# A change to a kernel

A Trainium2 kernel in Tile. Each change is traced through the code before it is run; then its result is given, and at the end why.

## The inputs

From the reference program:

~~~python
D_MODEL = 1024
BATCH = 1
SEQ = 256
DEPTH = 2
FOX_HEADS = 8
FOX_HEAD_DIM = 64
FOX_WIDTH = FOX_HEADS * FOX_HEAD_DIM
MLA_HEADS = 8
MLA_NOPE_DIM = 64
MLA_ROPE_DIM = 32
MLA_V_DIM = 64
MLA_WIDTH = MLA_HEADS * MLA_V_DIM
D_MIX = FOX_WIDTH + MLA_WIDTH
Q_LORA_RANK = 256
KV_LORA_RANK = 128
ROPE_THETA = 10000.0
IN_WIDTH = 3 * FOX_WIDTH + FOX_HEADS + Q_LORA_RANK + KV_LORA_RANK + MLA_ROPE_DIM
Q_BLOCK = 128
N_GROUPS = 8
EXPERTS_PER_GROUP = 4
N_EXPERTS = N_GROUPS * EXPERTS_PER_GROUP
TOP_K_IN_GROUP = 2
D_EXPERT = 256
EXPERT_BLOCK = 128
NORM_EPS = 1e-6
MIX_WIDTH = D_MODEL // 2
RET_HEAD_DIM = 128
RET_HEADS = MIX_WIDTH // RET_HEAD_DIM
RET_CHUNK = 128
ROPE_BASE = 10000.0
RWKV_HEAD_DIM = 64
RWKV_HEADS = MIX_WIDTH // RWKV_HEAD_DIM
DECAY_LORA = 64
AAA_LORA = 64
GATE_LORA = 128
CONV_WIDTH = 3
N_BRANCHES = 3
RET_COLS = 4 * MIX_WIDTH
RWKV_COLS = 3 * MIX_WIDTH + DECAY_LORA + AAA_LORA + GATE_LORA
CONV_COLS = 3 * MIX_WIDTH
N_GROUPS_2 = 4
TOP_K = 2
def setup_inputs(seed=0):
    out = dict(first_inputs(seed))
    for name, value in second_inputs(seed + 1).items():
        if name != "x":
            out[name + "_2"] = value
    return out
def setup_inputs(seed=0):
    import zlib
    import numpy as np
    out = dict(_drawn_inputs(seed))
    spreads = {}
    factors = {'q_norm': 2.889,
     'norm1_g_2': 3.206,
     'norm2_g_2': 3.994,
     'final_norm_g_2': 8.601,
     'b_ada_2': 2.672,
     'b_gate_2': 8.0,
     'ret_gn_g_2': 8.0,
     'rwkv_k_k_2': 17.804,
     'rwkv_gn_g_2': 29.979,
     'b_router_group_2': 22.755,
     'b_router_expert_2': 7.081}
    for name, (base, spread) in spreads.items():
        noise = np.random.default_rng([zlib.crc32(name.encode()), seed]).standard_normal(out[name].shape)
        drawn = base * np.exp(spread * noise) if base else spread * noise
        out[name] = __import__('jax').numpy.asarray(drawn.astype(out[name].dtype))
    for name, factor in factors.items():
        out[name] = (out[name] * factor).astype(out[name].dtype)
    return out
~~~

## The kernel

This version passes the check below. Parts that the changes do not touch are left out, as marked.

~~~python
import math
from contextlib import ExitStack, contextmanager, nullcontext
import numpy as np
import concourse.bass as bass
import concourse.tile as tile
from concourse import mybir
from concourse.bass import ds
F32 = mybir.dt.float32
BF = mybir.dt.bfloat16
F32R = mybir.dt.float32r
I32 = mybir.dt.int32
AF = mybir.ActivationFunctionType
OP = mybir.AluOpType
# ... lines 14 to 34 left out
P2, NP2 = _cols([("norm1", 8), ("norm2", 8), ("mu", 14)])
M2, NM2 = _cols([("b_gate", 24), ("ret_gn", 4), ("w0", 4),
                 ("a0", 4), ("k_k", 4), ("k_a", 4), ("r_k", 4), ("gn", 4), ("conv", 12), ("router", 8 * 36),
# ... lines 38 to 40 left out
C2, NC2 = _cols([("msn", 128), ("msk", 128), ("msl", 64), ("b1t", 64), ("b1l", 64), ("eye", 64), ("lev", 320),
                 ("sel2", 2), ("blk1", 128)])
# ... lines 43 to 56 left out
def consts2():
# ... lines 58 to 61 left out
    return fill(C2, NC2, dict(msn=np.concatenate([r < c, -1.0 * (r <= c)], 1), msk=np.concatenate([r < c, r <= c], 1),
                              msl=c < r, b1t=(r % 2 == 0) & (c == r + 1), b1l=(r % 2 == 1) & (c == r - 1), eye=r == c,
                              lev=np.concatenate(lev, 1), sel2=blk[:, ::64], blk1=blk))
# ... lines 65 to 99 left out
    def tile(self, shape, dt=F32, name=None):
        n, size = int(np.prod(shape[1:])), 2 if dt == BF else 1
        v = self.block[:shape[0], self.used:self.used + -(-n // size)]
        self.used += -(-n // size)
        if dt == BF:
            v = v.bitcast(BF)[:, :n]
        names = "abc"[:len(shape) - 1]
        return v.rearrange(f"p ({' '.join(names)}) -> p {' '.join(names)}", **dict(zip(names, shape[1:])))
class Stream:
# ... lines 109 to 111 left out
        self.pools, self.live, self.held = {}, {}, []
# ... lines 113 to 117 left out
    def pump(self):
        while self.next < len(self.seq):
            rings, parts = self.seq[self.next]
            ring = next((r for r in rings if r in self.pools and self.live[r] < self.pools[r][1]), None)
            if ring is None:
                return
            t = self.pools[ring][0].tile([128, 4096], F32, tag="w" + ring, name="w" + ring)
            for dst, src in parts:
                with self.tc.issue_after(self.last.ins) if self.last is not None else nullcontext():
                    self.last = self.engine.dma_start(dst(t), src)
# ... lines 128 to 135 left out
    def done(self, n=1):
        for _ in range(n):
# ... lines 138 to 140 left out
class Kernel:
# ... lines 142 to 146 left out
        self.offset = {}
# ... lines 148 to 179 left out
    def split(self, pool, src, shape, tags=("wh", "wl"), pool_every=0):
# ... lines 181 to 184 left out
        with self.after_norm():
            nc.scalar.copy(hv, src)
# ... lines 187 to 192 left out
        mm = self.nc.tensor.matmul
        mm(p, lhsT=lhs[0], rhs=rhs[0], start=first, stop=False)
        mm(p, lhsT=lhs[0], rhs=rhs[1], start=False, stop=False)
        self.last_mm = mm(p, lhsT=lhs[1], rhs=rhs[0], start=False, stop=last)
    def warm(self, p, n):
        rhs = self.ident_bf[:, None, :].to_broadcast([128, p.shape[1] // 128, 128])
        for _ in range(n):
# ... lines 200 to 214 left out
    def tok_units(self, pool, psum, w, n, x):
        ps = [psum.tile([128, n], F32, name="ptok", tag="mm") for _ in range(2)]
        for kk in range(4):
            ws = self.split(pool, w[:, 2 * kk:2 * kk + 2, :n], (2, 512)) if n == 512 else self.split_n(pool, w, kk, n)
            for j in range(2):
                k = 2 * kk + j
# ... lines 221 to 223 left out
            if kk < 3:
                yield
        return ps
    def split_n(self, pool, w, kk, n):
        nc = self.nc
        hi = pool.tile([128, 2, 512], F32R, name="wh", tag="wh", bufs=self.wbufs)
        lo = pool.tile([128, 2, 512], F32R, name="wl", tag="wl", bufs=self.wbufs)
        src = w[:, 2 * kk:2 * kk + 2, :n]
        with self.after_norm():
            nc.scalar.copy(hi[:, :, :n], src)
            nc.vector.tensor_tensor(lo[:, :, :n], src, hi[:, :, :n].bitcast(F32), op=OP.subtract)
        return hi, lo
    def split_slot(self, flat, src):
        nc = self.nc
        hi, lo = (flat(n, F32R).rearrange("p (c s) -> p c s", c=4) for n in ("xh", "xl"))
        nc.scalar.copy(hi, src)
        nc.vector.tensor_tensor(lo, src, hi.bitcast(F32), op=OP.subtract)
        return [(hi[:, c], lo[:, c]) for c in range(4)]
    def out_proj(self, pool, psum, work, mg, gate_row, part, tag="t5", bufs=4):
        for c in range(2):
            w = self.st.get().rearrange("p (k c) -> p k c", k=8)
            units = self.tok_units(pool, psum, w, 512, mg)
            for kk in range(3):
                next(units)
                if c and kk == 1:
# ... lines 249 to 275 left out
    def route_start(self, sb, psum, tag, wr, npart, bufs=1):
        self.rt = dict(wr=wr, n=wr.shape[2], ss=sb.tile([128, npart, 2], F32, name="rss"), part=0, npart=npart,
                       lt=psum.tile([128, 2, wr.shape[2]], F32, name="lt", tag=tag, bufs=bufs))
    def route_part(self, psum, tag, bufs, xT, junk, k0, nk):
# ... lines 280 to 284 left out
        for kk in range(0, nk, 2):
            p = psum.tile([128, 2, 2, 128], F32, name="pT", tag=tag, bufs=bufs)
            for i in range(2):
                for t in range(2):
                    k = k0 + kk + i
                    nc.tensor.transpose(p[:, i, t], self.H[:, t, 128 * k:128 * k + 128], self.ident)
            dst = xT[:, 256 * kk:256 * kk + 512]
            if kk % 4 == 0:
                nc.vector.tensor_copy(dst, p.rearrange("p i t s -> p (i t s)"))
            else:
                nc.scalar.copy(dst, p.rearrange("p i t s -> p (i t s)"))
            for i in range(2):
                for t in range(2):
                    k, o = k0 + kk + i, 256 * (kk + i) + 128 * t
                    self.last_lt = nc.tensor.matmul(rt["lt"][:, t], lhsT=xT[:, o:o + 128], rhs=rt["wr"][:, k], start=k == 0 and t == 0,
                                     stop=k == 7, skip_group_check=True)
    def route_end(self, sb, row):
# ... lines 302 to 306 left out
        L = self.logits[:, :, :rt["n"]]
        nc.vector.tensor_tensor(L, rt["lt"], self.rstd[:, :, None].to_broadcast([128, 2, rt["n"]]), op=OP.mult)
        if row is not None:
            nc.vector.tensor_tensor(L, L, row[:, None, :].to_broadcast([128, 2, rt["n"]]), op=OP.add)
    def normed(self, sb, work, psum, flat, hold, gain, shift=None):
        nc = self.nc
        scaled = [flat("scaled"), flat("scaled")]
        r = self.row_rstd(sb, scaled)
        for c in range(2):
            cc = slice(512 * c, 512 * c + 512)
            nc.scalar.activation(scaled[0][:, cc], self.H[:, 0, cc], AF.Copy, scale=r[:, 0:1])
            self.norm_diag = nc.vector.tensor_scalar(scaled[1][:, cc], self.H[:, 1, cc], r[:, 1:2], None, op0=OP.mult)
        hs = hold.tile([128, 4, 4, 256], F32R, name="hT", tag="w" + self.hold)
        self.warm(psum[0].tile([128, 512], F32, name="pwarm", tag="mm"), 10)
        hi, lo = (hs[:, 0], hs[:, 2]), (hs[:, 1], hs[:, 3])
        out = []
        for kk in range(4):
            p = psum[kk % len(psum)].tile([128, 2, 2, 128], F32, name="pT", tag="mm")
            for i in range(2):
                for t in range(2):
                    k = 2 * kk + i
                    nc.tensor.transpose(p[:, i, t], scaled[t][:, 128 * k:128 * k + 128], self.ident)
            for i in range(2):
                k = 2 * kk + i
                h, l = hi[k // 4][:, k % 4], lo[k // 4][:, k % 4]
                src, g = p[:, i].rearrange("p t s -> p (t s)"), gain[:, k:k + 1]
                if shift is None:
                    self.norm_act = nc.scalar.activation(h, src, AF.Copy, scale=g)
                    self.norm_dve = nc.vector.scalar_tensor_tensor(l, src, g, h.bitcast(F32), op0=OP.mult, op1=OP.subtract)
# ... lines 336 to 342 stand in the diff
                        nc.vector.tensor_scalar(f, src, g, b, op0=OP.mult, op1=OP.add)
                    nc.vector.tensor_tensor(l, f, h.bitcast(F32), op=OP.subtract)
                out.append((h, l))
        return out
    def hold_slots(self, rings, n):
        for _ in range(n):
            self.st.add(rings, [])
    def add_moe_loads(self, blk, l, rings):
        gu, dn = self.a[f"gu{blk}_{l}"], self.a[f"dn{blk}_{l}"]
        whole = lambda t: t
        if blk == 1:
            for p in range(NE // 2):
                if p == MID[blk]:
                    self.hold_slots(rings, 2)
                if p == NE // 2 - 1:
                    rings = rings.replace("b", "")
                for ab in range(2):
                    w = 1024 if p == NE // 2 - 1 and ab else 4096
                    self.st.add(rings, [(lambda t, o=o, w=w: t[:, o:o + w], gu[2 * p + ab, :, o:o + w])
                                        for o in range(0, 4096, w)])
                cut = 2 if p == NE // 2 - 1 else 1
                self.st.add(rings, [(lambda t, o=o, w=w: t[:, o:o + w], dn[e, :, i * w:(i + 1) * w])
                                    for w in [2048 // cut] for a, e in enumerate((2 * p, 2 * p + 1)) for i in range(cut)
                                    for o in [2048 * a + i * w]])
        else:
            for e in range(NE):
                if e == MID[blk]:
                    self.hold_slots(rings, 3)
                if e == NE - 1:
# ... lines 372 to 384 left out
        self.offset[name] = o
# ... lines 386 to 392 left out
    def rotary_tables(self, work, blk, name, n, out):
# ... lines 394 to 399 left out
        ang = work.tile([128, 2, n], F32, name="ang", tag="t5", bufs=3)
        for t in range(2):
            nc.vector.tensor_scalar(ang[:, t], inv[:, o:o + n], pf[:, t:t + 1], None, op0=OP.mult)
        k = work.tile([128, 2, n], F32, name="turns", tag="t5", bufs=3)
# ... lines 404 to 415 left out
    def rotate(self, pool, dst, x1, x2, cos, sin, shape, tag, bufs):
# ... lines 417 to 421 left out
        for d, u, v, op in ((dst[0], x1, x2, OP.subtract), (dst[1], x2, x1, OP.add)):
# ... lines 423 to 426 left out
    def add_mixer2_loads(self, l, rings):
        self.add_tiles(f"wm2_{l}", [n for _, _, n in mixer2_tiles()], rings)
# ... lines 429 to 436 left out
    def ada(self, sc, z, bias, mod, work, psum):
# ... lines 438 to 447 left out
        part = work.tile([128, 512], F32, name="adapart", tag="t5", bufs=3)
        nc.scalar.copy(part, pa)
# ... lines 450 to 454 left out
    def row_of(self, psum, dst, col, tag="mm"):
        nc = self.nc
        for c in range(2):
# ... lines 458 to 462 left out
            nc.scalar.copy(dst[:, 512 * c:512 * c + 512], p.rearrange("p a b -> p (a b)"))
    def mixer2(self, l, prm, mod, cs, nslot, hold, spare, spare_ring, late_ring, gs2, row):
        nc, tc = self.nc, self.tc
        norm1, mu = (prm[:, P2[n][0]:sum(P2[n])] for n in ("norm1", "mu"))
        cos, sin = cs
        with ExitStack() as ctx:
# ... lines 469 to 471 left out
            sb = ctx.enter_context(tc.tile_pool(name="m2", bufs=1, reuse_waits="tile"))
            work = ctx.enter_context(tc.tile_pool(name="m2w", bufs=2, reuse_waits="tile"))
            psum = ctx.enter_context(tc.tile_pool(name="m2p", bufs=4, space=PSUM, reuse_waits="tile"))
            flat = lambda name, dt=F32, tag="s": (eslots if tag == "s" else slots).tile([128, 1024], dt, name=name, tag=tag,
                                                                                        bufs=nslot[tag])
            dflat = lambda name, dt=F32: flat(name, dt, "d")
            feat = lambda name, tag="s": flat(name, F32, tag).rearrange("p (c s) -> p c s", c=4)
            tokm = lambda name, tag="s": flat(name, F32, tag).rearrange("p (t d) -> p t d", t=2)
            t5 = lambda shape, name: work.tile(shape, F32, name=name, tag="t5", bufs=3)
            ch = lambda shape, name: psum.tile(shape, F32, name=name, tag="ch", bufs=2)
            par = sb.tile([128, NM2], F32, name="par")
            nc.scalar.dma_start(par, self.a["mix2"][l])
            pv = lambda name: par[:, M2[name][0]:M2[name][0] + M2[name][1]]
            xa, xb = (spare.tile([128, 4096], F32, name=n, tag="w" + spare_ring) for n in ("xa", "xb"))
            carve = Carve(xa).tile
            xslot = lambda i: xb[:, 1024 * i:1024 * i + 1024]
            xfeat = lambda i: xslot(i).rearrange("p (c s) -> p c s", c=4)
            cst = carve([128, NC2])
            nc.scalar.dma_start(cst, self.a["c2"])
            cv = lambda name: cst[:, C2[name][0]:C2[name][0] + C2[name][1]]
            smask = carve([128, 256])
            nc.gpsimd.memset(smask, 1.0)
            nc.gpsimd.memset(smask.rearrange("p (c s) -> p c s", s=64)[:, :, 0:1], 0.0)
            mu1 = sb.tile([128, 14], F32, name="mu1")
            nc.vector.tensor_scalar(mu1, mu, -1.0, 1.0, op0=OP.mult, op1=OP.add)
            gs = sb.tile([128, 8], F32, name="gs")
            nc.vector.scalar_tensor_tensor(gs, mod[:, 8:16], 1.0, norm1, op0=OP.add, op1=OP.mult)
            hT = self.normed(sb, work, [psum], flat, hold, gs, mod[:, 0:8])
            def next_w(n=512, k=8):
# ... lines 501 to 513 stand in the diff
                nc.vector.tensor_reduce(m, xv, axis=AX.X, op=OP.add)
                nc.vector.tensor_scalar(m, m, 1.0 / hd, None, op0=OP.mult)
                nc.vector.tensor_tensor(xv, xv, m[:, :, :, None].to_broadcast([128, 2, nh, hd]), op=OP.subtract)
                sq = tokm("hsq", tag)
                nc.scalar.activation(sq, x, AF.Square)
                va = work.tile([128, 2, nh], F32, name="hv", tag=f"hv{nh}")
                nc.vector.tensor_reduce(va, sq.rearrange("p t (h d) -> p t h d", h=nh), axis=AX.X, op=OP.add)
                nc.vector.tensor_scalar(va, va, 1.0 / hd, eps, op0=OP.mult, op1=OP.add)
                r = work.tile([128, 2, nh], F32, name="hr", tag=f"hr{nh}")
                self.rsqrt(work, r.rearrange("p t h -> p (t h)"), va.rearrange("p t h -> p (t h)"), 2 * nh)
                nc.vector.tensor_tensor(xv, xv, r[:, :, :, None].to_broadcast([128, 2, nh, hd]), op=OP.mult)
            mg = [feat("mg", "d"), feat("mg", "d")]
            def gates(br):
                gt = [feat("gt", "d"), feat("gt", "d")]
                for hc in range(2):
                    w = next_w()
                    for c in range(4):
                        b = pv("b_gate")[:, 8 * br + 4 * hc + c:8 * br + 4 * hc + c + 1]
                        nc.scalar.activation(gt[hc][:, c], fproj(w, c), AF.Sigmoid, bias=b)
                        if c == 3:
                            self.st.done()
                        yield
                return gt
            def branch(br, y, gt, first):
                ys = self.split_slot(dflat, y)
                w = next_w(1024, 4)
                for o2 in range(4):
                    ws = self.split(work, w[:, :, 256 * o2:256 * o2 + 256], (4, 256))
                    for i in range(2):
                        p = psum.tile([128, 256], F32, name="pbr", tag="mm")
                        for k in range(4):
                            self.mm3(p, [x[:, k, 128 * i:128 * i + 128] for x in ws], ys[k], k == 0, k == 3)
                        oc = 2 * o2 + i
                        g, m = gt[oc // 4][:, oc % 4], mg[oc // 4][:, oc % 4]
                        if first:
                            nc.vector.tensor_tensor(m, g, p, op=OP.mult)
                        else:
                            nc.vector.tensor_tensor(g, g, p, op=OP.mult)
                            nc.gpsimd.tensor_tensor(m, m, g, op=OP.add)
                    if o2 == 3:
                        self.st.done()
                    yield
            def dense():
                cv_ = feat("cv", "d")
                w = next_w()
                for c in range(4):
                    nc.scalar.copy(cv_[:, c], fproj(w, c))
                    yield
                self.st.done()
                w = next_w()
                for c in range(4):
                    nc.vector.tensor_tensor(cv_[:, c], cv_[:, c], fproj(w, c), op=OP.mult)
                    yield
                self.st.done()
                cvw = pv("conv").rearrange("p (i c) -> p i c", i=3)
                yc = feat("yc", "d")
# ... lines 570 to 576 stand in the diff
                    nc.vector.tensor_tensor(yc[:, c], yc[:, c], fproj(w, c), op=OP.mult)
                    yield
                self.st.done()
                gt = yield from gates(2)
                yield from branch(2, yc, gt, True)
                decay = feat("decay")
                nc.scalar.dma_start(decay, self.a["decay"].rearrange("p (h i) -> p h i", h=4))
                bc = lambda x, t: x[:, t:t + 1, :].to_broadcast([128, 4, 64])
                def rotated(name, ps):
                    dst = tokm(name)
                    for t, p in enumerate(ps):
                        p = p.rearrange("p (h d) -> p h d", h=4)
                        d = dst[:, t].rearrange("p (h d) -> p h d", h=4)
                        self.rotate(work, (d[:, :, :64], d[:, :, 64:]), p[:, :, :64], p[:, :, 64:], bc(cos, t), bc(sin, t),
                                    [4, 64], "t5", 3)
                    self.st.done()
                    return dst
                def flipped(name, src):
                    tr = feat(name)
                    for h in range(4):
                        p = ch([128, 256], "prt")
                        for t in range(2):
                            nc.tensor.transpose(p[:, 128 * t:128 * t + 128], src[:, t, 128 * h:128 * h + 128], self.ident)
                        nc.scalar.copy(tr[:, h], p)
                    return tr
                rq = rotated("rq", (yield from tproj(next_w())))
                yield
                rk = rotated("rk", (yield from tproj(next_w())))
                yield
                qT = flipped("rqT", rq)
                rv, rg = tokm("rv"), tokm("rg")
                for t, p in enumerate((yield from tproj(next_w()))):
                    nc.scalar.copy(rv[:, t], p)
# ... lines 610 to 619 left out
                def scores(h):
# ... lines 621 to 623 left out
                    sc = t5([128, 384], "rsc")
# ... lines 625 to 628 left out
                for h in range(4):
# ... lines 630 to 638 left out
                    nc.scalar.copy(ro[:, :, 128 * h:128 * h + 128], p)
# ... lines 640 to 643 left out
                yr = feat("yr", "t")
                for c in range(4):
# ... lines 646 to 648 left out
                    nc.vector.tensor_scalar(yr[:, c], p, pv("ret_gn")[:, c:c + 1], None, op0=OP.mult)
# ... lines 650 to 657 left out
            def fill(n):
                for _ in range(n):
# ... lines 660 to 662 left out
            wa = carve([128, 256])
# ... lines 664 to 669 left out
            def project(name, m0, tag="s"):
                dst = feat(name, tag)
                w = next_w()
                for c in range(4):
                    shifted(dst[:, c], w, c, m0 + c)
                self.st.done()
                return dst
            k_ = project("k", 4)
            wal = pv("wa_lora")
            lw, a_ = xfeat(2), feat("a")
            for c in range(4):
                cc = slice(128 * c, 128 * c + 128)
                p = ch([128, 256], "plw")
                nc.tensor.matmul(p, lhsT=wal[:64, cc], rhs=wa[:64], start=True, stop=True)
                nc.scalar.activation(lw[:, c], p, AF.Sigmoid, bias=pv("w0")[:, c:c + 1])
                p = ch([128, 256], "pla")
                nc.tensor.matmul(p, lhsT=wal[64:, cc], rhs=wa[64:], start=True, stop=True)
                nc.scalar.activation(a_[:, c], p, AF.Sigmoid, bias=pv("a0")[:, c:c + 1])
            wr = pv("router").rearrange("p (k c) -> p k c", k=8)
            with tc.issue_after(self.last_mm.ins):
                pw = ch([128, 36], "pshift")
                for k in range(8):
                    nc.tensor.matmul(pw, lhsT=mod[:, 24 + k:25 + k].to_broadcast([128, 128]), rhs=wr[:, k], start=k == 0,
                                     stop=k == 7)
                nc.vector.tensor_tensor(row, row, pw, op=OP.add)
                nc.vector.tensor_tensor(wr, wr, gs2[:, :, None].to_broadcast([128, 8, 36]), op=OP.mult)
            rate = -math.exp(-0.5)
            cum = feat("cum")
            for c in range(4):
                nc.vector.tensor_tensor_scan(cum[:, c], smask, lw[:, c], 0.0, op0=OP.mult, op1=OP.add)
            nc.vector.tensor_tensor(lw, cum, lw, op=OP.subtract)
# ... lines 701 to 707 stand in the diff
                for c in range(4):
                    nc.tensor.matmul(pn[:, t, 2 * c:2 * c + 2], lhsT=sq[:, c, 128 * t:128 * t + 128], rhs=cv("sel2"),
                                     start=True, stop=True)
            kn = carve([128, 2, 8])
            nc.vector.tensor_scalar(kn, pn, 1e-12, None, op0=OP.max)
            kr = carve([128, 2, 8])
            self.rsqrt(sb, kr.rearrange("p t h -> p (t h)"), kn.rearrange("p t h -> p (t h)"), 16)
            for c in range(4):
                nc.vector.tensor_scalar(sq[:, c], a_[:, c], -1.0, pv("k_a")[:, c:c + 1], op0=OP.add, op1=OP.mult)
            nc.vector.scalar_tensor_tensor(k_, sq, 1.0, k_, op0=OP.add, op1=OP.mult)
            kt = k_
            r_ = project("r", 0)
            pk = ch([8, 2, 128], "pk")
            for t in range(2):
                nc.tensor.transpose(pk[:, t], kr[:, t], self.ident)
            v_ = project("v", 8, "t")
            krT = carve([8, 256])
            nc.vector.tensor_copy(krT, pk.rearrange("p t s -> p (t s)"))
            for c in range(4):
                p = ch([128, 256], "pkr")
                for i in range(2):
                    h = 2 * c + i
# ... lines 730 to 736 stand in the diff
            for h in range(2):
                nc.vector.tensor_tensor(KRv[h][:, :, :, 0], by_chunk(kk, h), by_chunk(lw, h), op=OP.mult)
            e = feat("e")
            nc.scalar.activation(e, cum, AF.Exp, scale=-rate)
            Ki, Bi = feat("Ki"), feat("Bi")
            nc.vector.tensor_tensor(Bi, a_, e, op=OP.mult)
            nc.vector.tensor_tensor(Ki, kt, e, op=OP.mult)
            e = feat("e")
            nc.scalar.activation(e, cum, AF.Exp, scale=rate)
            for h in range(2):
                nc.vector.tensor_tensor(KRv[h][:, :, :, 1], by_chunk(r_, h), by_chunk(e, h), op=OP.mult)
# ... lines 748 to 760 stand in the diff
                nc.tensor.matmul(p, lhsT=cv("blk1"), rhs=r_[:, c], start=True, stop=True)
                nc.vector.tensor_tensor(bon[:, c], v_[:, c], p, op=OP.mult)
            NA, MB, X, Y = ([None] * 2 for _ in range(4))
            j8 = lambda x: x.rearrange("p (j x) -> p j x", j=8)
            m8 = lambda name: cv(name)[:, None, :].to_broadcast([128, 8, 64])
            half = [slice(0, 64), slice(64, 128)]
            pairs = [(c, i) for c in range(4) for i in range(2)]
            def matrices(ct):
                NA[ct], MB[ct] = j8(flat("NA")), j8(xslot(2 + ct))
                xy = tokm("XY")
                X[ct], Y[ct] = j8(xy[:, 0]), j8(xy[:, 1])
                for dst, kind, mask in ((NA[ct], 0, "msn"), (MB[ct], 1, "msk")):
                    for hf in range(2):
                        p = ch([128, 4, 128], "pmat")
                        for c, i in pairs:
                            q = 2 * ct + hf
                            kd = KRv[c // 2][half[i], c % 2, q].rearrange("p k s -> p (k s)")
                            nc.tensor.matmul(p[half[i], c], lhsT=(Bi, Ki)[kind][half[i], c, 64 * q:64 * q + 64], rhs=kd,
                                             start=True, stop=True)
                        nc.vector.tensor_tensor(dst[:, 4 * hf:4 * hf + 4], p,
                                                cv(mask)[:, None, :].to_broadcast([128, 4, 128]), op=OP.mult)
                p = ch([128, 8, 64], "pmat")
                for hf in range(2):
                    for c, i in pairs:
                        q = 2 * ct + hf
                        nc.tensor.matmul(p[half[i], 4 * hf + c], lhsT=KRv[c // 2][half[i], c % 2, q, 0],
                                         rhs=Bi[half[i], c, 64 * q:64 * q + 64], start=True, stop=True)
                na = NA[ct][:, :, :64]
                nc.vector.scalar_tensor_tensor(Y[ct], na, -1.0, m8("b1t"), op0=OP.mult, op1=OP.mult)
                nc.vector.tensor_tensor(Y[ct], Y[ct], m8("eye"), op=OP.add)
                nc.vector.scalar_tensor_tensor(X[ct], p, -1.0, m8("b1l"), op0=OP.mult, op1=OP.mult)
                nc.vector.tensor_tensor(X[ct], X[ct], m8("eye"), op=OP.add)
            def mm8(p, lhs, rhs):
                for j in range(8):
                    for i in range(2):
                        nc.tensor.matmul(p[half[i], j], lhsT=lhs[half[i], j], rhs=rhs[half[i], j], start=True, stop=True)
            Ws = [carve([128, 8, 64]) for _ in range(2)]
            def double(lev):
                W = Ws
                for ct in range(2):
                    p = ch([128, 8, 64], "pw")
                    mm8(p, NA[ct][:, :, :64], X[ct])
                    nc.vector.tensor_tensor(W[ct], p, cv("lev")[:, 64 * lev:64 * lev + 64][:, None, :].to_broadcast(
                        [128, 8, 64]), op=OP.mult)
                fill(1)
                if lev < 4:
                    for ct in range(2):
                        px = ch([128, 8, 64], "px")
                        mm8(px, Y[ct], W[ct])
                        nc.vector.tensor_tensor(X[ct], X[ct], px, op=OP.subtract)
                fill(1)
                for ct in range(2):
                    py = ch([128, 8, 64], "py")
                    mm8(py, W[ct], Y[ct])
                    nc.vector.tensor_tensor(Y[ct], Y[ct], py, op=OP.subtract)
            for ct in range(2):
# ... lines 817 to 823 stand in the diff
                    p = ch([128, 2, 4, 64], "ptr")
                    for hf in range(2):
                        q = 2 * t + hf
                        for c in range(4 if q < 3 or src is v_ else 0):
                            for i in range(2):
# ... lines 829 to 841 stand in the diff
                ct, hf = divmod(q, 2)
                S0, S1 = Sts[q % 2], Sts[(q + 1) % 2]
                nav, mbv = NA[ct][:, 4 * hf:4 * hf + 4], MB[ct][:, 4 * hf:4 * hf + 4]
                pyt = psum.tile([128, 4, 64], F32, name="pyt", tag="y", bufs=1)
                pr = psum.tile([128, 4, 64], F32, name="pr", tag="r", bufs=1)
                def acc(p, lhs, rhs, first):
                    for c, i in pairs:
                        nc.tensor.matmul(p[half[i], c], lhsT=lhs(c)[half[i]], rhs=rhs[half[i], c], start=first and c == 0,
                                         stop=not first, skip_group_check=True)
                kr = lambda k: lambda c: KRv[c // 2][:, c % 2, q, k]
                acc(pr, lambda c: mbv[:, c, :64], Vt[:, q], True)
                if q:
                    acc(pr, kr(0), S0, False)
                nc.vector.tensor_copy(R, pr)
                pu = psum.tile([128, 4, 64], F32, name="pu", tag="r", bufs=1)
                for c, i in pairs:
                    nc.tensor.matmul(pu[half[i], c], lhsT=Y[ct][half[i], 4 * hf + c], rhs=R[half[i], c], start=True, stop=True)
                fill(1)
                nc.vector.tensor_copy(U, pu)
                if q < 3:
# ... lines 862 to 872 stand in the diff
                    acc(pyt, kr(1), S0, False)
                nc.scalar.copy(ytv[:, q], pyt)
                fill(1)
            self.st.ring(spare_ring, spare, 2)
            self.st.pump()
            head_norm(yt.rearrange("p (t d) -> p t d", t=2), 8, 64, 64e-5, "s")
            yw = feat("yw", "t")
            for c in range(4):
                p = ch([128, 256], "pyT")
                for q in range(4):
                    for i in range(2):
                        nc.tensor.matmul(p[half[i], 64 * q:64 * q + 64], lhsT=ytv[:, q, c], rhs=self.ident[:, half[i]],
                                         start=True, stop=True)
                nc.vector.scalar_tensor_tensor(yw[:, c], p, pv("gn")[:, c:c + 1], bon[:, c], op0=OP.mult, op1=OP.add)
                p = ch([128, 256], "pg")
                nc.tensor.matmul(p, lhsT=pv("g_lora")[:, 128 * c:128 * c + 128], rhs=gd, start=True, stop=True)
                nc.vector.tensor_tensor(yw[:, c], yw[:, c], p, op=OP.mult)
            late.append(yw)
            fill(1000)
            g1 = dflat("g1")
            self.row_of(psum, g1, mod[:, 16:24])
            ms = self.split_slot(dflat, mg[0]) + self.split_slot(dflat, mg[1])
            junk = flat("junk", F32, "t")
            self.route_start(sb, psum, "y", wr, 2)
            part = lambda c: self.route_part(psum, "ch", 2, flat("rT", F32, "t"), junk, 4 * c, 4)
            self.out_proj(work, psum, work, ms, g1, part, bufs=3)
            self.route_end(sb, row)
    def mixer1(self, l, prm, cst, bf, cs, nslot, hold, early, filler):
        nc, tc = self.nc, self.tc
        pv = lambda name: prm[:, P1[name][0]:P1[name][0] + P1[name][1]]
        cos, sin = cs
        with ExitStack() as ctx:
            slots = ctx.enter_context(tc.tile_pool(name="m1s", bufs=nslot, reuse_waits="tile"))
            sb = ctx.enter_context(tc.tile_pool(name="m1", bufs=1, reuse_waits="tile"))
            work = ctx.enter_context(tc.tile_pool(name="m1w", bufs=2, reuse_waits="tile"))
            flat = lambda name, dt=F32: slots.tile([128, 1024], dt, name=name, tag="s")
            feat = lambda name: flat(name).rearrange("p (c s) -> p c s", c=4)
# ... lines 910 to 914 left out
            hT = self.normed(sb, work, [psum, att], flat, hold, pv("attn_norm"))
            wA = self.st.get()[:, :8 * 424].rearrange("p (k c) -> p k c", k=8)
            A = sb.tile([128, 2, 424], F32, name="A")
            for t, p in enumerate(self.tok_proj(work, psum, wA, 424, hT)):
                nc.scalar.copy(A[:, t], p)
# ... lines 920 to 948 left out
            qT, kT, fv = feat("fqT"), feat("fkT"), tokm("fv")
            def fox_feat(dst, sc):
                w = self.st.get().rearrange("p (k c) -> p k c", k=8)
                for c in range(4):
                    nc.scalar.activation(dst[:, c], self.feat_proj(work, psum, w, c, hT), AF.Copy, scale=sc)
                self.st.done()
            gens = []
            def fill(n):
                for _ in range(n):
# ... lines 958 to 960 left out
            def fill_ada():
                for _ in range(2):
# ... lines 963 to 966 left out
            junk = work.tile([128, 256], F32, name="junk", tag="t5", bufs=3)
            for t in range(2):
                for i, (c0, n) in enumerate(((8, 256), (264, 128))):
                    with tc.issue_after(ln.ins):
                        nc.scalar.activation(junk[:, :n], A[:, t, c0:c0 + n], AF.Square, scale=n ** -0.5,
# ... lines 972 to 980 left out
            for i, (dst, c0, g) in enumerate(((cqT[:, 0], 8, pv("q_norm")[:, 0:1]), (cqT[:, 1], 136, pv("q_norm")[:, 1:2]),
                                              (ckT, 264, pv("kv_norm")))):
# ... lines 983 to 985 left out
                nc.vector.tensor_scalar(dst, p.rearrange("p t s -> p (t s)"), g, None, op0=OP.mult)
            kpe = work.tile([128, 2, 4, 32], F32, name="kpe", tag="t5", bufs=3)
            self.rotate(work, (kpe[:, :, 0, 0:16], kpe[:, :, 0, 16:32]), A[:, :, 392:408], A[:, :, 408:424], cos, sin,
                        [2, 16], "t5", 3)
# ... lines 990 to 1003 left out
            wr = pv("router").rearrange("p (k c) -> p k c", k=8)
            nc.vector.tensor_tensor(wr, wr, pv("ffn_norm")[:, :, None].to_broadcast([128, 8, 40]), op=OP.mult)
            qn, kn, mv = feat("qn"), feat("kn"), tokm("mv")
            qrT = sb.tile([128, 2, 256], F32, name="qrT")
            def latent():
                def feat_major(dst, lhs, rhs):
# ... lines 1010 to 1012 left out
                    nc.scalar.copy(dst, p)
# ... lines 1014 to 1021 left out
                qr = work.tile([128, 2, 8, 32], F32, name="qr", tag="t5", bufs=3)
                pq4 = pq.rearrange("p t (h d) -> p (t h) d", h=8)
                qr4 = qr.rearrange("p t h d -> p (t h) d")
                for t in range(2):
                    hh = slice(8 * t, 8 * t + 8)
                    bc = lambda x: x[:, t:t + 1, :].to_broadcast([128, 8, 16])
                    self.rotate(work, (qr4[:, hh, :16], qr4[:, hh, 16:]), pq4[:, hh, :16], pq4[:, hh, 16:], bc(cos),
                                bc(sin), [8, 16], "t5", 3)
# ... lines 1030 to 1048 left out
            def attention(psum, V, gain, scores, scale, ready):
                hi, lo = (flat(n, F32R).rearrange("p (c s) -> p c s", c=4) for n in ("mixh", "mixl"))
                sm = work.tile([128, 2, 8], F32, name="sm")
                def finish(pr, ox):
# ... lines 1053 to 1056 left out
                    nc.scalar.activation(hi[:, pr], p, AF.Copy, scale=g)
# ... lines 1058 to 1068 left out
                for pr in range(4):
                    P = [work.tile([128, 384], F32, name=f"P{i}") for i in range(2)]
                    nm = work.tile([128, 2, 2], F32, name="nm")
                    for i in range(2):
                        for t, (q, c) in enumerate(span):
                            nc.vector.tensor_reduce(nm[:, i, t:t + 1], ps[i][:, c], axis=AX.X, op=OP.max)
                        nc.vector.tensor_scalar(nm[:, i], nm[:, i], -scale, None, op0=OP.mult)
                        for t, (q, c) in enumerate(span):
                            nc.scalar.activation(P[i][:, c], ps[i][:, c], AF.Exp, bias=nm[:, i, t:t + 1], scale=scale,
# ... lines 1078 to 1080 left out
                    for i in range(2):
# ... lines 1082 to 1085 left out
                        (nc.scalar.copy if i else nc.vector.tensor_copy)(PT[i], pt)
# ... lines 1087 to 1100 left out
                    sq = work.tile([128, 2, 2, 64], F32, name="sq", tag="t5", bufs=3)
                    nc.scalar.activation(sq, ox, AF.Square, scale=0.125)
# ... lines 1103 to 1127 left out
            attention(att, fv, pv("fox_out"), fox_scores, 1.0, lambda pr, h, l: mixed.append((h, l)))
# ... lines 1129 to 1161 left out
            attention(att, mv, pv("mla_out"), mla_scores, 96.0 ** -0.5, ready)
            junk = work.tile([128, 512], F32, name="junk", tag="t5", bufs=3)
# ... lines 1164 to 1189 left out
        m1, m2 = (small.tile(groups, F32, name=n) for n in ("m1", "m2"))
# ... lines 1191 to 1201 left out
        nc.vector.tensor_reduce(m2, el2, axis=AX.X, op=OP.max)
        tt(sel, ig, gi[:, :, None].to_broadcast(groups), op=OP.is_equal)
        c2 = small.tile(every, F32, name="c2")
        tt(c2, el2, spread(m2), op=OP.is_equal)
# ... lines 1206 to 1253 left out
    def gather(self, psum, xg, disp, gain, shift, w, both=False):
        nc = self.nc
        for half in range(2):
# ... lines 1257 to 1262 left out
            for i in range(4):
                k = 4 * half + i
                g, b = gain[:, k:k + 1], 0.0 if shift is None else shift[:, k:k + 1]
                if both and i % 2:
                    nc.vector.tensor_scalar(xg[:, k], p[:, i], g, b, op0=OP.mult, op1=OP.add)
                else:
                    nc.scalar.activation(xg[:, k], p[:, i], AF.Identity, scale=g, bias=b)
# ... lines 1270 to 1278 left out
    def moe(self, blk, l, gain, shift, gate_col, nring, final):
        nc, tc = self.nc, self.tc
        iota = self.c("iota1")
        with ExitStack() as ctx:
            self.ring(ctx, "b", nring)
            sb = ctx.enter_context(tc.tile_pool(name="moe", bufs=1, reuse_waits="tile"))
# ... lines 1285 to 1311 left out
            def combine(q):
# ... lines 1313 to 1317 left out
                nc.scalar.copy(P, pt)
# ... lines 1319 to 1324 left out
            if gate_col is not None:
# ... lines 1326 to 1350 left out
            def down(u, dn, pgu):
# ... lines 1352 to 1354 left out
                Y = state[q][2]
# ... lines 1356 to 1369 left out
                for ab, e in enumerate(es):
                    for jo in range(4):
                        dst, src = Y[32 * e:32 * e + 32, 256 * jo:256 * jo + 256], pd[32 * jo:32 * jo + 32, ab]
                        if gate_row is None:
                            nc.vector.tensor_copy(dst, src)
                        else:
                            g = gate_row[32 * jo:32 * jo + 32, 256 * jo:256 * jo + 256]
                            nc.vector.tensor_tensor(dst, src, g, op=OP.mult)
            def spilled(slots):
                Y = work.tile([128, D], F32, name="Y", bufs=1)
# ... lines 1380 to 1389 left out
            for u in range(units):
# ... lines 1391 to 1393 left out
                if u == MID[blk]:
                    combine(q - 1)
                    slots = [self.st.get() for _ in range(2 if blk == 1 else 3)]
                    spilled(slots)
                    self.st.done(len(slots))
                gus = [self.st.get() for _ in range(2)]
                dn = self.st.get()
                if u == units - 1 and final is not None:
# ... lines 1402 to 1415 left out
            if final is not None:
                small = [G[:, 0, 2 * i:2 * i + 2] for i in range(3)]
                self.final_norm(block, block[:, 3 * D:], small, blk == 2)
    def add_out(self, work, p, t, c, gate_row, tag="ygate", bufs=2):
        nc = self.nc
        h = self.H[:, t, 512 * c:512 * c + 512]
        if gate_row is None:
# ... lines 1423 to 1474 left out
    def overflow_fetch(self, blk, l, sb, work, psum, slots, tables, gain, shift, b):
# ... lines 1476 to 1478 left out
        sl = slice(0, 1) if b is None else ds(b, 1)
        pcol = sb.tile([128, 2, 1], F32, name="pcol")
        nc.vector.tensor_copy(pcol, ptab[:, :, sl])
        gcol = sb.tile([128, 2, 1], F32, name="gcol")
        nc.vector.tensor_copy(gcol, gtab[:, :, sl])
        ecol = sb.tile([1, 1], I32, name="ecol")
        nc.vector.tensor_copy(ecol, eid[:, sl])
        ev = nc.values_load(ecol[0:1, 0:1], min_val=0, max_val=NE - 1)
        gu, dn = self.a[f"gu{blk}_{l}"], self.a[f"dn{blk}_{l}"]
# ... lines 1488 to 1496 left out
        nc.vector.tensor_tensor(gdo, disp, gcol.to_broadcast([128, 2, CAP]), op=OP.mult)
# ... lines 1498 to 1504 left out
        nc.scalar.copy(P, pt)
        return tiles, d, xo, P
    def overflow_block(self, blk, work, psum, acc, fetched, Y, gate_row):
        nc = self.nc
        tiles, d, xo, P = fetched
# ... lines 1510 to 1534 left out
        for jo in range(4):
            dst, src = Yo[:, 256 * jo:256 * jo + 256], pd[32 * jo:32 * jo + 32]
            if gate_row is None:
                nc.vector.tensor_copy(dst, src)
            else:
                nc.vector.tensor_tensor(dst, src, gate_row[32 * jo:32 * jo + 32, 256 * jo:256 * jo + 256], op=OP.mult)
# ... lines 1541 to 1544 left out
    def final_block(self, blk, gain):
        ring = next(r for r, (_, cap) in self.st.pools.items() if self.st.live[r] < cap and r in ("aq" if blk == 1 else "cyfs"))
# ... lines 1547 to 1551 left out
    def final_norm(self, block, junk, small, last):
# ... lines 1553 to 1560 left out
        nc.scalar.activation(self.H[:, 0], gained[0], AF.Copy, scale=r[:, 0:1])
# ... lines 1562 to 1565 left out
    def run(self):
# ... lines 1567 to 1569 left out
        prm2 = g.tile([128, 2, NP2], F32, name="prm2")
# ... lines 1571 to 1580 left out
        with ExitStack() as ctx:
# ... lines 1582 to 1600 left out
            cv = lambda name: c1[:, C1[name][0]:C1[name][0] + C1[name][1]]
            cmask = prms.tile([128, 128], BF, name="cmask")
            nc.gpsimd.tensor_copy(cmask, cv("cmask"))
            sel = prms.tile([24, 8], BF, name="sel24")
            nc.gpsimd.tensor_copy(sel, cv("sel24")[:24])
            nc.vector.tensor_tensor(self.tri_bf, cv("tri_i"), self.ident, op=OP.subtract)
            cst = (cv("tri_i"), self.c("one").to_broadcast([128, 128]), cmask, sel)
# ... lines 1608 to 1626 left out
            prms = ctx.enter_context(tc.tile_pool(name="prm2", bufs=1, reuse_waits="tile"))
# ... lines 1628 to 1631 left out
                gs2 = prms.tile([128, 8], F32, name="gs2")
# ... lines 1633 to 1644 left out
def _pack(inp):
# ... lines 1646 to 1654 left out
    prm1, prm2 = np.zeros((2, 128, NP1), np.float32), np.zeros((2, 128, NP2), np.float32)
    mix2 = np.zeros((2, 128, NM2), np.float32)
    def put(dst, table, l, name, v):
        c, n = table[name]
        dst[l, :, c:c + n] = v
# ... lines 1660 to 1662 left out
    for l in range(2):
# ... lines 1664 to 1666 left out
        o[f"wm2_{l}"] = np.concatenate([lay(x[n][l][c] if n == "w_branch_2" else x[n][l][:, c[0]:c[1]])
                                        for n, c, _ in mixer2_tiles()])
        for name, src in (("attn_norm", "attn_norm"), ("q_norm", "q_norm"), ("kv_norm", "kv_norm"),
                          ("fox_out", "fox_out_norm"), ("mla_out", "mla_out_norm"), ("ffn_norm", "ffn_norm")):
            put(prm1, P1, l, name, _feat(x[src][l]))
        put(prm1, P1, l, "router", router(x["w_group"], x["w_router"], l))
        for name, src in (("norm1", "norm1_g"), ("norm2", "norm2_g"), ("b_gate", "b_gate"), ("ret_gn", "ret_gn_g"),
                          ("mu", "rwkv_mu"), ("w0", "rwkv_w0"), ("a0", "rwkv_a0"), ("k_k", "rwkv_k_k"),
                          ("k_a", "rwkv_k_a"), ("r_k", "rwkv_r_k"), ("gn", "rwkv_gn_g"), ("conv", "conv_w")):
# ... lines 1676 to 1701 left out
~~~

## The check

Each version is built for the chip and then run in the instruction-level simulator with its race detector on. The run must end, and the outputs must be finite and agree with the reference within bounds. A version can fail by a data race, a semaphore race, a deadlock, NaN or inf, wrong values, a read of memory that it has not written, or a refusal by the build. The simulator fills memory that was never written with NaN and refuses most reads of bytes that still belong to an earlier tile. Tile gives a tile its slot at its first write; tiles of one tag take their slots in the order in which the code first writes them, while other ready work may be reordered; a deadlock over slots is found when the kernel is built.

## Change 1, to the kernel above

~~~diff
--- before.py
+++ after.py
@@ -336,7 +336,7 @@
                 else:
                     b = shift[:, k:k + 1]
                     nc.scalar.activation(h, src, AF.Identity, scale=g, bias=b)
-                    f = work.tile([128, 256], F32, name="hf", tag="shm")
+                    f = work.tile([128, 256], F32, name="hf", tag="t5", bufs=3)
                     if i:
                         nc.scalar.activation(f, src, AF.Identity, scale=g, bias=b)
                     else:
@@ -501,13 +501,14 @@
                 return self.st.get()[:, :k * n].rearrange("p (k c) -> p k c", k=k)
             fproj = lambda w, c: self.feat_proj(work, psum, w, c, hT)
             tproj = lambda w: self.tok_units(work, psum, w, 512, hT)
+            moved = [sb.tile([128, 256], F32, name="shm") for _ in range(2)]
+            for m in moved:
+                nc.gpsimd.memset(m[:, :1], 0.0)
             def shifted(dst, w, c, mc):
                 p = fproj(w, c)
-                m = work.tile([128, 256], F32, name="shm", tag="shm")
-                nc.scalar.activation(m, p, AF.Copy, scale=mu[:, mc:mc + 1])
-                nc.vector.scalar_tensor_tensor(dst[:, 1:], p[:, 1:], mu1[:, mc:mc + 1], m[:, :255], op0=OP.mult,
-                                               op1=OP.add)
-                nc.vector.tensor_scalar(dst[:, :1], p[:, :1], mu1[:, mc:mc + 1], None, op0=OP.mult)
+                m = moved[mc % 2]
+                nc.scalar.activation(m[:, 1:], p[:, :255], AF.Copy, scale=mu[:, mc:mc + 1])
+                nc.vector.scalar_tensor_tensor(dst, p, mu1[:, mc:mc + 1], m, op0=OP.mult, op1=OP.add)
             def head_norm(x, nh, hd, eps, tag):
                 xv = x.rearrange("p t (h d) -> p t h d", h=nh)
                 m = work.tile([128, 2, nh], F32, name="hm", tag=f"hm{nh}")
@@ -570,7 +571,7 @@
                 w = next_w()
                 for c in range(4):
                     u = cv_[:, c]
-                    nc.vector.tensor_scalar(yc[:, c], u, cvw[:, 2, c:c + 1], None, op0=OP.mult)
+                    nc.scalar.activation(yc[:, c], u, AF.Copy, scale=cvw[:, 2, c:c + 1])
                     for i, d in ((1, 1), (0, 2)):
                         nc.vector.scalar_tensor_tensor(yc[:, c, d:], u[:, :256 - d], cvw[:, i, c:c + 1], yc[:, c, d:],
                                                        op0=OP.mult, op1=OP.add)
@@ -701,7 +702,7 @@
             nc.scalar.activation(lw, lw, AF.Exp, scale=rate)
             kk, sq = feat("kk"), xfeat(3)
             for c in range(4):
-                nc.vector.tensor_scalar(kk[:, c], k_[:, c], pv("k_k")[:, c:c + 1], None, op0=OP.mult)
+                nc.scalar.activation(kk[:, c], k_[:, c], AF.Copy, scale=pv("k_k")[:, c:c + 1])
             nc.scalar.activation(sq, kk, AF.Square)
             pn = ch([128, 2, 8], "pn")
             for t in range(2):
@@ -730,7 +731,7 @@
                     nc.tensor.matmul(p[64 * i:64 * i + 64], lhsT=self.ident[:8, h:h + 1].to_broadcast([8, 64]), rhs=krT,
                                      start=True, stop=True)
                 nc.vector.tensor_tensor(kk[:, c], kk[:, c], p, op=OP.mult)
-            nc.gpsimd.tensor_tensor(a_, a_, kk, op=OP.mult)
+            nc.vector.tensor_tensor(a_, a_, kk, op=OP.mult)
             KR = [xslot(0), xslot(1)]
             KRv = [x.rearrange("p (c q k s) -> p c q k s", c=2, q=4, k=2) for x in KR]
             by_chunk = lambda x, h: x[:, 2 * h:2 * h + 2].rearrange("p c (q s) -> p c q s", q=4)
@@ -748,13 +749,8 @@
             for c in range(4):
                 nc.vector.scalar_tensor_tensor(r_[:, c], r_[:, c], pv("r_k")[:, c:c + 1], kt[:, c], op0=OP.mult,
                                                op1=OP.mult)
-            lamc, nlam = (sb.tile([128, 4, 4], F32, name=n) for n in ("lamc", "nlam"))
+            lamc = sb.tile([128, 4, 4], F32, name="lamc")
             nc.vector.tensor_copy(lamc, e[:, :, 63::64])
-            nc.vector.tensor_scalar(nlam, lamc, -1.0, None, op0=OP.mult)
-            for dst, src, lam in ((kt, Ki, lamc), (a_, Bi, nlam)):
-                dst, src = (x.rearrange("p c (q s) -> p (c q) s", q=4) for x in (dst, src))
-                nc.vector.tensor_tensor(dst, src, lam.rearrange("p c q -> p (c q)")[:, :, None].to_broadcast([128, 16, 64]),
-                                        op=OP.mult)
             bon = feat("bon", "t")
             for c in range(4):
                 p = ch([128, 256], "pbon")
@@ -817,7 +813,7 @@
                 matrices(ct)
             tokp = lambda name: flat(name).rearrange("p (q c x) -> p q c x", q=4, c=4)
             toks = []
-            for name, src in (("Vt", v_), ("Kt", kt), ("Bt", a_)):
+            for name, src in (("Vt", v_), ("Kt", Ki), ("Bt", Bi)):
                 dst = tokp(name)
                 toks.append(dst)
                 for t in range(2):
@@ -829,13 +825,13 @@
                                 nc.tensor.matmul(p[half[i], hf, c], lhsT=src[:, c, 64 * q:64 * q + 64],
                                                  rhs=self.ident[:, half[i]], start=True, stop=True)
                     n = 2 if not t or src is v_ else 1
-                    nc.scalar.copy(dst[:, 2 * t:2 * t + n], p[:, :n])
+                    nc.scalar.activation(dst[:, 2 * t:2 * t + n], p[:, :n], AF.Copy, scale=-1.0 if src is Bi else 1.0)
                 fill(1)
             Vt, Kt, Bt = toks
             for lev in range(5):
                 double(lev)
             Sts = [carve([128, 4, 64]) for _ in range(2)]
-            R, U, sl = (carve([128, 4, 64]) for _ in range(3))
+            R, U = (carve([128, 4, 64]) for _ in range(2))
             yt = flat("yt")
             ytv = yt.rearrange("p (q c v) -> p q c v", q=4, c=4)
             for q in range(4):
@@ -862,11 +858,10 @@
                     pz = ch([128, 4, 64], "pz")
                     acc(pz, lambda c: Kt[:, q, c], Vt[:, q], True)
                     acc(pz, lambda c: Bt[:, q, c], U, False)
+                    lam = lamc[:, :, q:q + 1].to_broadcast([128, 4, 64])
                     if q:
-                        nc.gpsimd.tensor_tensor(sl, S0, lamc[:, :, q:q + 1].to_broadcast([128, 4, 64]), op=OP.mult)
-                        nc.vector.tensor_tensor(S1, sl, pz, op=OP.add)
-                    else:
-                        nc.vector.tensor_copy(S1, pz)
+                        nc.vector.tensor_tensor(S1, S0, pz, op=OP.add)
+                    nc.vector.tensor_tensor(S1, S1 if q else pz, lam, op=OP.mult)
                 acc(pyt, lambda c: mbv[:, c, 64:], Vt[:, q], True)
                 acc(pyt, lambda c: nav[:, c, 64:], U, False)
                 if q:
~~~

### Trace

1. Hunks in order.
 - `normed`: the `hf` tile moves from tag `shm` to tag `t5`, bufs 3, in `work`.
 - `shifted`: two persistent `[128,256]` tiles from `sb` (name `shm`), with column 0 memset on GpSimd. The shift now happens on the write into `m`, and one full-width VectorE op writes `dst`.
 - `dense`: the first conv tap moves to ScalarE.
 - `kk`: the k_k scaling moves to ScalarE.
 - `a_*kk` moves from GpSimd to VectorE.
 - `nlam` and the lam scaling of `kt` and `a_` are removed.
 - `toks` takes `Ki` and `Bi`, and the sign goes into the PSUM copy.
 - `sl` leaves the carve.
 - The state update becomes (S0 + pz)·lam.

2. `hf`. It is `[128,256]` F32, 1 KiB per partition. Tag `t5` already holds `[128,512]` and `[128,384]` F32 tiles with bufs 3, so the slot size does not grow. Each `f` is written, read once by the subtract, then free. Three slots rotate without a cycle. `f` is written in full by either branch before that read.

3. `shifted`, arithmetic. The old form was dst[j] = mu1·p[j] + mu·p[j-1] for j≥1, and dst[0] = mu1·p[0]. The new `m[:, 1:]` takes mu·p[0..254], and `m[:, :1]` holds 0.0 from the memset. `dst = p*mu1 + m` gives the same values. Column 0 is never overwritten, and columns 1..255 are written on each call before the read. The operands are one PSUM tensor and one SBUF tensor, which is legal on VectorE. GpSimd writes SBUF only.

4. `shifted`, slots. The line is `moved = [sb.tile([128, 256], F32, name="shm") for _ in range(2)]`, with no tag and no bufs. The pool is `sb = ...tile_pool(name="m2", bufs=1, ...)`. Are these two tiles in two slots or one? Tiles made by one statement under one name share a tag by default, and with no `bufs` on the call a tag has as many slots as the pool's `bufs`, here 1. The kernel's own naming fits this: `P = [work.tile([128, 384], F32, name=f"P{i}") for i in range(2)]` and `lamc, nlam = (sb.tile(..., name=n) ...)` give distinct names where two tiles live together. Pairs that share a name, such as `ps` in `tok_units` or `xa, xb`, sit on a tag with several slots. Here both tiles therefore share one slot.

5. Run by hand. `memset(moved[0][:, :1])` is the first write of tile 0, and it takes the only `shm` slot. `memset(moved[1][:, :1])` is the first write of tile 1. It needs tile 0 released, and the release depends on every accessor of tile 0.
 Those accessors are all `shifted` calls with even `mc`: `project("k", 4)` with mc 4 and 6, `project("r", 0)` with mc 0 and 2, and `project("v", 8, "t")` with mc 8 and 10. More calls may stand in left-out lines.

6. Could a reordering finish all even calls first and only then start tile 1? Calls with odd `mc` (5, 7, 1, 3, 9, 11) write `moved[1]`, so they cannot run before its slot exists. Each of them reads a projection tile from `feat_proj`. That body is left out, but the PSUM pool has `bufs=4`, and its tiles are first written in code order within a tag. With tag `mm`, and counting only the printed calls, the tiles of mc 5 and 7 are held unread, then those of mc 1 and 3, making four held tiles. On that count the next tile, for mc 8, finds no free bank, so the even call mc 8 cannot run. A tag with fewer slots closes the cycle sooner.
 So tile 1 waits for tile 0's release, which waits for mc 8, which waits for a bank held by mc 5, which waits for tile 1. Issuing in written order would stop even sooner, at the second memset.

7. Remaining places, `dense` and `kk`. `activation(..., AF.Copy, scale=[128,1])` on SBUF computes the same product. `yc[:, c]` is written in full before the two accumulating taps. `kk` is written per c before the Square.

8. `a_*kk` on VectorE has two full-partition SBUF inputs, both starting in quadrant 0. `a_` is then read by `Bi = a_*e`, as before.

9. State update. Previously Kt = lam·Ki and Bt = -lam·Bi, with S1 = lam·S0 + Ktᵀ·V + Btᵀ·U. lam depends on the key partition, on c and on q, and never on the token within chunk q. It therefore factors out: lam·(S0 + Kiᵀ·V - Biᵀ·U). The copy's `scale=-1.0 if src is Bi` supplies the sign.
 For q=0 only `pz` enters, and `S1 if q else pz` picks it, so the unwritten S1 is not read. For q=1 and q=2, S1 is added and then scaled in place by VectorE in order. Tile tracks the dependence.

10. Slot life on tag `s`. `Ki` and `Bi` now live through `toks`, while `k_` and `a_` end earlier, at the `r_k` product and the `Bi` product. Two tiles replace two, so demand does not rise. The lines changed by removing `sl` only shrink the carve, which is a bump allocation of 256 columns. The printed lines show no later reader of `nlam` or `sl`.

11. Weighing. The arithmetic of every hunk holds. The one fault is the pair of long-lived `shm` tiles on a single slot of a bufs=1 pool, both first written before either is finished with. It does not depend on timing and would be met while the build schedules slots, before any value is computed. The forecast is a deadlock over slots. The residual doubt is whether the default tag treats the two tiles as one.

Verdict before the run: it deadlocks (chance of passing: 7 in 100).

### Result

The version deadlocked.

~~~text
DeadlockException: Deadlock detected!
Tile gs2_13653 (needed by I-13654, InstTensorScalarPtr from kernel.py::1629) is waiting for a slot of tag 'gs2' (without tag= or offset=, a tile's tag is its name) of pool 'prm2' (bufs=1); all of that tag's slots are held by gs2_6816.
Tile shm_6928 (needed by I-6930, InstMemset from kernel.py::506) is waiting for a slot of tag 'shm' (without tag= or offset=, a tile's tag is its name) of pool 'm2' (bufs=1); all of that tag's slots are held by shm_6927.
Tile pfeat_7255 (needed by I-7260, InstMatmult from kernel.py::194) is waiting for a slot of tag 'mm' of pool 'm2p' (bufs=4); all of that tag's slots are held by pfeat_6965, pfeat_7032, pfeat_7094, pfeat_7224.
Tile wh_7324 (needed by I-7326, InstTensorCopy from kernel.py::186) is waiting for a slot of tag 'wh' (without tag= or offset=, a tile's tag is its name) of pool 'm2w' (bufs=2); all of that tag's slots are held by wh_7256, wh_7287.
Tile wc_7447 (needed by I-7448, InstDMACopy from kernel.py::127) is waiting for a slot of tag 'wc' (without tag= or offset=, a tile's tag is its name) of pool 'ringc' (bufs=3); all of that tag's slots are held by wc_6996, wc_7125, wc_7317.
If the tiles on a line above must be live at the same time, raise bufs= for their tag or give some of them another tag.
  line 1692, in kernel: with tile.TileContext(nc, schedule_with_timeline_sim=True) as tc:
~~~

## Trying a fix

Steps 4 and 5 found it: shm_6928 (I-6930, the second memset) waits for the one slot of tag 'shm' in pool 'm2' (bufs=1), held by shm_6927. A repair that keeps both tiles must supply two slots; distinct names do, as with P0 and P1, without altering the pool.

~~~diff
--- before.py
+++ after.py
@@ -502,5 +502,5 @@
             fproj = lambda w, c: self.feat_proj(work, psum, w, c, hT)
             tproj = lambda w: self.tok_units(work, psum, w, 512, hT)
-            moved = [sb.tile([128, 256], F32, name="shm") for _ in range(2)]
+            moved = [sb.tile([128, 256], F32, name=f"shm{i}") for i in range(2)]
             for m in moved:
                 nc.gpsimd.memset(m[:, :1], 0.0)
~~~

Tags shm0 and shm1 each hold one tile, so both memsets get a slot and odd calls no longer wait for even ones. The space is 2 KiB per partition in m2, while the former two-slot shm tag of m2w, also 2 KiB, is gone. The remaining risk is a fault that the build stop hid, such as the longer life of Ki and Bi on tag s or rounding in the new state update; steps 9 and 10 argue against both. Chance of passing: 90 in 100.

The patched version passed the check.

The run confirms that the name collision stopped the build and that no second fault in the change fails the check; the patched version was not run on a chip. The patch cures the fault and gives up no part of the change. `bufs=2` on that `sb.tile` call would serve as well. "steps 9 and 10 argue against both" overstates: step 9 shows the algebra, not its rounding. No run tested the other hunks alone.

## Why change 1 failed

The deciding rule is printed in the message itself: without `tag=` or `offset=`, a tile's tag is its name. The two `shm` tiles, under one name in a `bufs=1` pool and with no `bufs=` on their own call, therefore share one slot, though every later pair of calls needs both. Before the change, `shifted` made its tile inside each call with `tag="shm"` in `work`, a `bufs=2` pool, and finished with it in that call, so no call needed the tile of an earlier one.

On a chip. The build stops while the instructions are being ordered, so no program exists and nothing reaches a chip.

The trace in hindsight. Steps 4 and 5 decided it, and the run of the patched version bears them out: separate names were enough.

Step 4 is false where it says "Pairs that share a name, such as `ps` in `tok_units` or `xa, xb`". `xa` and `xb` have different names (`name=n`) and share only the tag `"w" + spare_ring`.

Step 6 assigns the four held tiles to mc 5, 7, 1 and 3 and the blocked call to mc 8. That rests on left-out lines: `feat_proj` and the code before `project("k", 4)`. The message confirms four held `pfeat` tiles but gives no mc. It also settles the doubts about the default tag and about which tag the projections use. The trace named no second fault, and the run showed none.

To carry over. When per-call scratch tiles become persistent ones made in a comprehension, check that each gets its own tag (its name, where no `tag=` or `offset=` is given), or that `bufs` covers all that live together. With one shared name in a `bufs=1` pool, and no `tag=`, `offset=` or `bufs=` on the call, the second tile's first write waits for the last use of the first.
